# A change to a kernel

A Trainium2 kernel in raw Bass. Each change is traced through the code before it is run; then its result is given, and at the end why.

## The inputs

From the reference program:

~~~python
D_MODEL = 1024
BATCH = 1
SEQ = 512
DEPTH = 1
DEC_BATCH = 8
DEC_SEQ = 16
PAST_LEN = 1024
CHUNK = 64
GM_CHUNK = 128
GM_HEADS = 8
GM_HEAD_DIM = 128
GM_WIDTH = GM_HEADS * GM_HEAD_DIM
SSD_HEADS = 16
SSD_HEAD_DIM = 64
SSD_WIDTH = SSD_HEADS * SSD_HEAD_DIM
SSD_GROUPS = 2
SSD_STATE = 128
CONV_W = 4
CONV_DIM = SSD_WIDTH + 2 * SSD_GROUPS * SSD_STATE
D_MIX = GM_WIDTH + SSD_WIDTH
D_IN_PROJ = 2 * GM_WIDTH + SSD_WIDTH + CONV_DIM + SSD_HEADS
D_FF = 2816
N_MOD = 9
EPS = 1e-6
kernel_name = "hymba_gmlp_ssd_macaron_adaln_stream"
_drawn_inputs = setup_inputs
def setup_inputs(seed: int = 0) -> dict:
    key = jax.random.key(seed)
    ks = jax.random.split(key, 25)
    f32 = jnp.float32
    def nrm(k, shape, s):
        return jax.random.normal(k, shape, f32) * s
    dt0 = jnp.exp(jax.random.uniform(ks[17], (DEPTH, SSD_HEADS), f32, math.log(1e-3), math.log(1e-1)))
    return {
        "x_prompt": nrm(ks[0], (BATCH, SEQ, D_MODEL), 1.0),
        "x_sample": nrm(ks[1], (DEC_BATCH, DEC_SEQ, D_MODEL), 1.0),
        "state_ssm": nrm(ks[2], (DEPTH, DEC_BATCH, SSD_HEADS, SSD_HEAD_DIM, SSD_STATE), 0.1),
        "state_conv": nrm(ks[3], (DEPTH, DEC_BATCH, CONV_W - 1, CONV_DIM), 0.5),
        "c_prompt": nrm(ks[4], (BATCH, D_MODEL), 1.0),
        "c_sample": nrm(ks[5], (DEC_BATCH, D_MODEL), 1.0),
        "w_ada": nrm(ks[6], (DEPTH, D_MODEL, N_MOD * D_MODEL), 0.5 * D_MODEL ** -0.5),
        "b_ada": nrm(ks[7], (DEPTH, N_MOD * D_MODEL), 0.02),
        "norm_g": 1.0 + nrm(ks[8], (DEPTH, 3, D_MODEL), 0.02),
        "ffn_w1": nrm(ks[9], (DEPTH, 2, D_MODEL, 2 * D_FF), D_MODEL ** -0.5),
        "ffn_w2": nrm(ks[10], (DEPTH, 2, D_FF, D_MODEL), D_FF ** -0.5),
        "w_in": nrm(ks[11], (DEPTH, D_MODEL, D_IN_PROJ), D_MODEL ** -0.5),
        "gm_norm_g": 1.0 + nrm(ks[12], (DEPTH, GM_WIDTH), 0.02),
        "gm_ws": nrm(ks[13], (DEPTH, GM_HEADS, GM_CHUNK, GM_CHUNK), GM_CHUNK ** -0.5),
        "gm_b": 1.0 + nrm(ks[14], (DEPTH, GM_HEADS, GM_CHUNK), 0.02),
        "conv_w": nrm(ks[15], (DEPTH, CONV_W, CONV_DIM), CONV_W ** -0.5),
        "conv_b": nrm(ks[16], (DEPTH, CONV_DIM), 0.02),
        "dt_bias": dt0 + jnp.log(-jnp.expm1(-dt0)),
        "a_log": jnp.log(jax.random.uniform(ks[18], (DEPTH, SSD_HEADS), f32, 1.0, 16.0)),
        "d_skip": 1.0 + nrm(ks[19], (DEPTH, SSD_HEADS), 0.1),
        "ssd_norm_g": 1.0 + nrm(ks[20], (DEPTH, SSD_WIDTH), 0.02),
        "w_out": nrm(ks[21], (DEPTH, D_MIX, D_MODEL), D_MIX ** -0.5),
        "final_norm_g": 1.0 + nrm(ks[22], (D_MODEL,), 0.02),
        "w_ada_final": nrm(ks[23], (D_MODEL, 2 * D_MODEL), 0.5 * D_MODEL ** -0.5),
        "b_ada_final": nrm(ks[24], (2 * D_MODEL,), 0.02),
    }
def setup_inputs(seed=0):
    import zlib
    import numpy as np
    out = dict(_drawn_inputs(seed))
    spreads = {}
    factors = {'gm_norm_g': 8.398,
     'gm_b': 46.035,
     'd_skip': 5.295,
     'ssd_norm_g': 32.939,
     'final_norm_g': 2.875,
     'b_ada_final': 2.833}
    for name, (base, spread) in spreads.items():
        noise = np.random.default_rng([zlib.crc32(name.encode()), seed]).standard_normal(out[name].shape)
        drawn = base * np.exp(spread * noise) if base else spread * noise
        out[name] = __import__('jax').numpy.asarray(drawn.astype(out[name].dtype))
    for name, factor in factors.items():
        out[name] = (out[name] * factor).astype(out[name].dtype)
    return out
~~~

## The kernel

This version passes the check below. Parts that the changes do not touch are left out, as marked.

~~~python
from contextlib import ExitStack
import concourse.bass as bass
from concourse import mybir
F32 = mybir.dt.float32
F32R = mybir.dt.float32r
ACT = mybir.ActivationFunctionType
ALU = mybir.AluOpType
AX = mybir.AxisListType
P = 128
D_MODEL = 1024
SEQ = 512
DEC_BATCH = 8
DEC_SEQ = 16
TOK = SEQ + DEC_BATCH * DEC_SEQ
HALF = TOK // 2
BANK = 512
TT = TOK // P
ST = TT - 1
KD = D_MODEL // P
NSTR = 1 + DEC_BATCH
GRP = TOK // DEC_SEQ
D_FF = 2816
FF_TILES = D_FF // P
PARTS = (4, 4, 4, 4, 3, 3)
PART0 = (0, 4, 8, 12, 16, 19)
PLAIN = 2
KQ = KD // 2
WB = KQ * P
SLOTS = 7
# ... lines 30 to 44 left out
MODT = (N_MOD + 2) * KD
# ... lines 46 to 60 left out
PAIR = 2 * DEC_SEQ
ADA_COLS = 2 * P
ADA_FIRST = 2 * D_MODEL // ADA_COLS
# ... lines 64 to 66 left out
FIRST_ROWS = {0: (1,), 1: (2, 3), 2: (4,), 3: (5,), 4: (6,), 5: (7,)}
FIRST_COLS = {0: (0, 1), 1: (2, 3), 3: (4, 5), 5: (6, 7)}
ADA_MAIN = N_MOD * D_MODEL // ADA_COLS
ADA_ALL = (N_MOD + 2) * D_MODEL // ADA_COLS
DUOS = (ADA_ALL - ADA_FIRST) // 2
DUO_GAP = (12, 14)
def trunk_program(nc, x_prompt, x_sample, state_ssm, state_conv, c_prompt, c_sample, w_ada, b_ada, norm_g,
# ... lines 74 to 83 left out
    xT = sb("xT", [P, KD * TOK])
    hn_hi = sb("hn_hi", [P, KD * TOK], F32R)
    hn_lo = sb("hn_lo", [P, KD * TOK], F32R)
# ... lines 87 to 93 left out
    modc = sb("modc", [P, MODT, NSTR])
    gate = sb("gate", [P, 3, KD * GRP])
    par = sb("par", [P, N_PAR])
    ident = sb("ident", [P, P])
    ones_mean = sb("ones_mean", [P, 1])
    ones = sb("ones", [P, P])
    upto = sb("upto", [P, 2, P])
    after = sb("after", [P, 2, P])
    after_r = sb("after_r", [P, 2, P], F32R)
    stream_of = sb("stream_of", [P, DEC_BATCH])
    rT = sb("rT", [P, TOK])
    ssum = sb("ssum", [P, TOK])
    sq = sb("sq", [P, TOK])
    tmp = [sb(f"tmp{i}", [P, TOK]) for i in range(2)]
    tms = [sb(f"tms{i}", [P, P]) for i in range(2)]
    xadd = sb("xadd", [P, TOK])
    eps_t = sb("eps_t", [P, 1])
    rcol = sb("rcol", [P, TT])
# ... lines 112 to 127 left out
    hid_hi = sb("hid_hi", [P, KQ * TOK], F32R, reg)
    hid_lo = sb("hid_lo", [P, KQ * TOK], F32R, reg)
# ... lines 130 to 197 left out
    y_row = sb("y_row", [P, TT, D_MODEL], stack=reg)
    reg.close()
    acc = [ps("acc0", 2 * BANK), ps("acc1", 2 * BANK)]
    pB = ps("pB", 2 * BANK)
    pC = ps("pC", 2 * BANK)
# ... lines 203 to 218 left out
    d_mm, d_row, d_tr, d_sum = sem("d_mm"), sem("d_row"), sem("d_tr"), sem("d_sum")
    ch_mm, ch_row, ch_tr, ch_sum = (
        sem("ch_mm"), sem("ch_row"), sem("ch_tr"), sem("ch_sum"))
    mod_ready = sem("mod_ready")
# ... lines 223 to 227 left out
    blk_hi, blk_lo, blk_done, s_sum = sem("blk_hi"), sem("blk_lo"), sem("blk_done"), sem("s_sum")
    snap, c_sum, silu_done, hidp_done, down_used = (
# ... lines 230 to 232 left out
    x_ready = sem("x_ready")
    hhi_ready, hid_ready = sem("hhi_ready"), sem("hid_ready")
    sq_ready, sq_added = sem("sq_ready"), sem("sq_added")
    rms_mm, rms_sqrt, rcol_ready, r_tr, rinv_ready = (
        sem("rms_mm"), sem("rms_sqrt"), sem("rcol_ready"), sem("r_tr"), sem("rinv_ready"))
    rs_ready, ssum_zero = sem("rs_ready"), sem("ssum_zero")
    half_done, xhalf_ready, sqhalf_ready = sem("half_done"), sem("xhalf_ready"), sem("sqhalf_ready")
    prod_ready, tms_ready = sem("prod_ready"), sem("tms_ready")
# ... lines 241 to 272 left out
    z_tr, z_rowed, row_done, y_out = sem("z_tr"), sem("z_rowed"), sem("row_done"), sem("y_out")
# ... lines 274 to 277 left out
    def tile(t, f):
        return t[:, bass.ds(f * TOK, TOK)]
    def kxn(w, k, n):
        return w[:, 0:k * n].rearrange("p (k n) -> p k n", n=n)
    def mod40(q, f):
        g = gate[:, q, bass.ds(f * GRP, GRP)]
        return g.rearrange("p (h g) -> p h g", h=2).unsqueeze(3).broadcast_to([P, 2, GRP // 2, DEC_SEQ])
# ... lines 285 to 287 left out
        return ap[:, h * HALF:(h + 1) * HALF]
    def wd_of(s, t):
        c, g = divmod(s, SSD_G)
# ... lines 291 to 300 stand in the diff
    def by_stream(ap, n=DEC_SEQ):
        return ap.rearrange("p (b t) -> p b t", t=n)
    ch_rows = [pC[:, i * BANK:i * BANK + ADA_COLS] for i in range(2)]
    q_rows = [pB[:, q * ADA_COLS:(q + 1) * ADA_COLS] for q in range(2)]
    q_cols = [pB[:, BANK + q * 2 * P:BANK + (q + 1) * 2 * P] for q in range(2)]
    ch_cols = [pB[:, i * BANK:i * BANK + 2 * NSTR] for i in range(2)]
    xdt, xds = sq[:, 0:HG * HDIM], xadd[:, 0:HG * HDIM]
# ... lines 308 to 359 left out
    N_PAIR = FF_TILES
    PART_OF = [part for part, kh in enumerate(PARTS) for _ in range(kh)]
    BLK_PAIR, BLK_DOWN, JOB_PAIR, JOB_DOWN, JOB_END = [], [], [], [], []
    for part, kh in enumerate(PARTS):
# ... lines 364 to 370 left out
    NB, JOBS = JOB_END[-1], len(JOB_END)
    SLOT_OF, RAW0 = ((0, 1, 2, 3, 6, 4, 5), (4, 5, 6, 0, 1, 2, 3)), (0, 1)
    FIRST_ROLES = (0, 5, 2, 1, 4, 3, 6)
    BLOCK = {}
# ... lines 375 to 377 left out
    for part, b in enumerate(BLK_DOWN):
# ... lines 379 to 381 left out
    def job_of(b):
        kind, p, j = BLOCK[b]
# ... lines 384 to 395 left out
    def source_of(fi, b):
        kind, p, j = BLOCK[b]
        w = raw[raw_of(fi, job_of(b))]
        if kind == "down":
            c = j % KQ
            return w[:, 0:PARTS[p] * WB].rearrange("p (k n) -> p k n", n=WB)[:, :, c * P:(c + 1) * P]
        if kind == "plain":
            c = (0, 2, 1, 3)[j] if p == 0 else j
            return w[:, c * WB:(c + 1) * WB]
        return (w[:, 0:WB], w[:, 2 * WB:3 * WB], s2w[:, :], w[:, 3 * WB:4 * WB], s1w[:, :], w[:, WB:2 * WB],
                w[:, 0:WB])[j]
    def slot_as(fi, b, lo):
# ... lines 408 to 413 stand in the diff
        return fi * (N_PAIR - PLAIN) + p - PLAIN
    def third_beside(fi, part):
        return fi == 1 and PARTS[part] == KQ - 1
    LOWS_BESIDE = ((0,), (), (), (1,), (2,), (3,), (4,), (5, 6, 7))
    def down_halves(fi, part, d):
        if d == 2 and third_beside(fi, part):
            p = PART0[part] + PARTS[part] - 1
# ... lines 421 to 459 left out
    def after_first(i):
        return not isinstance(i, int) or i > 0
    def evacuated(eng, n, i=0):
# ... lines 463 to 469 stand in the diff
            eng.wait_ge(s, v)
    block = top.enter_context(nc.Block())
    @block.sync
    def _(sp):
        def first_col(col):
            return col if isinstance(col, int) else sp.snap(col)
        def load_unit(n, i, rows, col):
            col = first_col(col)
            wait(sp, wlo_done, n - 1 + i * 2)
            if isinstance(i, int) and n < 2:
                sp.wait_ge(blk_lo, JOB_END[JOBS - 2])
            k = KD
            sp.dma_start(kxn(wraw[n % 2], k, P), rows[:, :, bass.ds(col, P)]).then_inc(w_in_sb[n % 2], 16)
        def load_duo(duo, js=range(2)):
            m = ADA_FIRST + 2 * duo
            src, c = (wada, m) if m < ADA_MAIN else (wadaf, m - ADA_MAIN)
            if duo == DUO_GAP[0] + 1:
                sp.wait_ge(blk_done, BLK_DOWN[-1])
# ... lines 488 to 724 left out
    def _(pe):
        mm = nc.tensor.matmul
        def unit(n, i, hi, lo, k_ready, ks=None):
            p, kt = n % 2, KD
            wh, wl = (kxn(weights(n, i, t, kt * P), kt, P) for t in range(2))
            ks = range(kt) if ks is None else ks
# ... lines 731 to 742 left out
        def unit_by_halves(n, i, hi, lo, k_ready):
            p, kt = n % 2, KD
# ... lines 745 to 747 left out
            for h in range(2):
# ... lines 749 to 754 left out
                if h == 0:
                    last.then_inc(half_done, 1)
# ... lines 757 to 763 left out
        def two_units(n, k_ready):
            for k in range(KD):
# ... lines 766 to 769 left out
                for d in range(2):
                    unit(n + d, 0, hn_hi, hn_lo, lambda k: None, ks=(k,))
        def hn_wait(m):
            return lambda k: pe.wait_ge(hn_ready, m * KD + k + 1)
# ... lines 774 to 788 stand in the diff
                        pe.wait_ge(sqhalf_ready, j + 1)
                    elif c == HALF // P:
                        pe.wait_ge(sq_ready, m * KD)
                    last = mm(out[:, c * P:(c + 1) * P], sq[:, c * P:(c + 1) * P],
                              ones_mean[:, 0:1].broadcast_to([P, P]), start=False, stop=(c >= ST - 1))
            last.then_inc(rms_mm, 1)
        def spread_r(m):
            pe.wait_ge(rcol_ready, m + 1)
            out = pC if m else acc[0]
            for c in (ST, *range(ST)):
                last = nc.tensor.transpose(out[:, c * P:(c + 1) * P], rcol[:, c:c + 1].broadcast_to([P, P]), ident[:, :])
                if c == ST:
                    last.then_inc(r_tr, 1)
            last.then_inc(r_tr, 1)
        def to_tokens(out, src, used, v):
            wait(pe, used, v)
# ... lines 805 to 877 left out
        def plain_first(fi):
            g = fi * NB
            order = [j // 2 + KQ * (j % 2) for j in range(KD)] if fi else FIRST_TILE
            rows, cols = (FIRST_ROWS, FIRST_COLS) if fi == 0 else ({}, {})
# ... lines 882 to 923 left out
        def product(fi, b, out, block, first, groups=None):
# ... lines 925 to 970 left out
        def first_downs(fi, part):
            b, kt, third = fi * NB + BLK_DOWN[part], PARTS[part], third_beside(fi, part)
            other = kt - 1 if kt == KQ - 1 else kt - 2
            pe.wait_ge(hid_ready, fi * N_PAIR + PART0[part] + kt - 1)
            for stretch in range(2):
                for d in range(3 if third else 2):
                    end = other if d else kt - 1
                    ks = range(end, kt) if stretch else range(end)
# ... lines 979 to 981 left out
                    if 0 in ks:
                        pe.wait_ge(blk_lo, b + d + 1)
                        if d == 0:
                            wait(pe, down_used, (fi * len(PARTS) + part) * KD)
                        elif d == 1:
                            pe.wait_ge(c_sum, 3 * (wino_before(fi, PART0[part] + kt - 1) + 1))
                    elif d == 0:
                        pe.wait_ge(hid_ready, fi * N_PAIR + PART0[part] + kt)
# ... lines 990 to 993 left out
                    for k, t, h in left:
                        last = mm(a[h], w[t // 2][:, k, :],
                                  (hid_hi, hid_lo)[t % 2][:, k * TOK + h * HALF:k * TOK + (h + 1) * HALF],
# ... lines 997 to 1020 stand in the diff
            pe.wait_ge(blk_lo, fi * NB + b + 1)
            if d == 1:
                pe.wait_ge(c_sum, 3 * (wino_before(fi, PART0[part] + kt - 1) + 1))
            else:
                wait(pe, down_used, before + max(d - 1 - int(third_beside(fi, part) and d < 5), 0))
            halves_first = part == len(PARTS) - 1 and d == KD - 1
            w = [slot_as(fi, b, lo) for lo in range(2)]
# ... lines 1028 to 1039 stand in the diff
                          (hid_hi, hid_lo)[t % 2][:, k * TOK + h * HALF:k * TOK + (h + 1) * HALF],
                          start=(k == 0 and t == 0), stop=(k == kt - 1 and t == 2))
                if halves_first and h == 0 and k == kt - 1 and t == 2:
                    last.then_inc(half_done, 1)
            last.then_inc(blk_done, 1)
        def ffn(fi):
            cols = None
            for part, kh in enumerate(PARTS):
                for p in range(PART0[part], PART0[part] + kh):
# ... lines 1049 to 1056 left out
                    cols = DUO_ROWS[fi].get(p)
                    if cols is not None:
                        duo_rows(cols)
# ... lines 1060 to 1065 stand in the diff
                    down(fi, part, d)
                    if d == 0:
                        duo_cols(cols)
# ... lines 1069 to 1076 left out
        pe.wait_ge(d_sum, DUO_GAP[0])
# ... lines 1078 to 1299 left out
        for d in range(2):
            unit(U_OG + d, 0, gm_hi, gm_lo, lambda k: pe.wait_ge(gm_ready, KD - 1), ks=range(KD - 1))
# ... lines 1302 to 1313 left out
        def oy(i):
            for d in range(2):
                unit(U_OY + d, i, hn_hi, hn_lo, lambda k: pe.wait_ge(yfm_split, k + 1))
        repeat(pe, None, 0, 0, KD // 2 - 1, oy)
        unit(U_OY + KD - 2, 0, hn_hi, hn_lo, lambda k: None)
        unit_by_halves(U_OY + KD - 1, 0, hn_hi, hn_lo, lambda k: None)
        mean_square(3)
        spread_r(3)
# ... lines 1322 to 1334 stand in the diff
        A = nc.scalar.activation
        def hi(n, i=0):
            if isinstance(i, int) and n + 2 * i >= U_END:
# ... lines 1338 to 1340 left out
            if isinstance(i, int) and n < 2:
                act.wait_ge(blk_done, NB - 3 + n)
            if not isinstance(i, int) or n + 2 * i not in (U_X + 2, U_OG + 2):
                wait(act, unit_done, i * 2 + (n - 1))
            A(weights(n, i, 0, w), wraw[p][:, 0:w], ACT.Copy).then_inc(whi_done, 1)
        def done(n, i=0):
            act.wait_ge(unit_done, i * 2 + (n + 1))
        def blk(fi, b):
            if b >= NB:
                return
            kind, p, j = BLOCK[b]
            if kind == "wino" and j in S_AT:
                act.wait_ge(s_sum, 4 * wino_before(fi, p) + (FIRST_S_AT if p == PLAIN else S_AT)[j])
            elif fi == 0 and kind == "plain" and p == 0:
                act.wait_ge(first_in[j // 2], 32)
# ... lines 1356 to 1362 stand in the diff
        def rms_root(m):
            act.wait_ge(rms_mm, m)
            A(rcol[:, :], pC[:, 0:TOK].rearrange("p (c x) -> p c x", x=P)[:, :, 0], ACT.Sqrt, bias=eps_t[:, 0:1]
              ).then_inc(rms_sqrt, 1)
        def copy_r(m):
            src = pC if m else acc[0]
            act.wait_ge(r_tr, 2 * m + 1)
            A(rT[:, SEQ:TOK], src[:, SEQ:TOK], ACT.Copy).then_inc(rs_ready, 1)
            act.wait_ge(r_tr, 2 * m + 2)
# ... lines 1372 to 1385 stand in the diff
            act.wait_ge(x_ready, ready)
            A(half_of(sq, 1), half_of(tile(xT, KD - 1), 1), ACT.Square).then_inc(sq_ready, 1)
        def norm(m, hn0, shift):
            for f in range(KD):
                b = modc[:, shift + f, 0:1]
                act.wait_ge(prod_ready, prod0[0] + f + 1)
                act.wait_ge(tms_ready, tms0[0] + f + 1)
                A(tile(hn_hi, f), tmp[f % 2][:, :], ACT.Identity, bias=b).then_inc(nhi_ready, 1)
# ... lines 1394 to 1396 left out
        def shifted(fi, order, j, shift):
            t, k = hn_f(order[j])[:, 0:SEQ], shift + order[j]
            act.wait_ge(prod_ready, prod0[0] + j + 1)
            if fi == 0:
                act.wait_ge(mod_ready, j // 2 + 1)
            A(t, t, ACT.Identity, bias=modc[:, k, 0:1], scale=modc[:, KD + k, 0:1]).then_inc(hnf_ready, 1)
        def high(fi, order, j):
            act.wait_ge(hnf_ready, fi * KD + j + 1)
            act.wait_ge(tms_ready, tms0[0] + j + 1)
            A(tile(hn_hi, order[j]), hn_f(order[j]), ACT.Copy).then_inc(nhi_ready, 1)
# ... lines 1407 to 1509 left out
        def wino_pair(fi, p):
# ... lines 1511 to 1549 left out
            if p == PLAIN:
                if p in DUO_ROWS[fi]:
                    duo_row(DUO_ROWS[fi][p])
                act.wait_ge(c_sum, 3 * n + 1)
                snapshot("s0", x_bank[(p + 1) % 2], SLOTS + 1)
            else:
                act.wait_ge(c_sum, 3 * (n + 1))
            A(silg[:, 0:HALF], c11, ACT.Silu)
            act.wait_ge(blk_done, fi * NB + b + 7)
            A(silg[:, HALF:TOK], x, ACT.Silu).then_inc(silu_done, 1)
# ... lines 1560 to 1562 left out
        def ffn(fi, squares):
            last_part = len(PARTS) - 1
            for part, kh in enumerate(PARTS):
# ... lines 1566 to 1571 left out
                        duo_row(DUO_ROWS[fi][p])
                if part == last_part and fi == 0:
                    act.wait_ge(setup_in, 16 * (7 + 3))
# ... lines 1575 to 1599 stand in the diff
        blk(0, 4)
        ffn(0, 0)
        rms_root(1)
        copy_r(1)
        act.wait_ge(mod_ready, 5)
# ... lines 1605 to 1609 left out
        A(stT[:, :, :], pB[:, BANK:BANK + CT * 24].rearrange("p (j r) -> p j r", r=24), ACT.Copy).then_inc(st_done, 1)
        done(U_X)
        A(split2(sq[0:2 * QUAD, :]), halves(pC)[0:2 * QUAD], ACT.Copy).then_inc(dt_rowed, 1)
        def softplus():
# ... lines 1614 to 1616 left out
            A(dt_e[:, :], dt_e[:, :], ACT.Ln, bias=1.0).then_inc(dt_e_ready, 1)
# ... lines 1618 to 1687 left out
        def make_bblk(g):
            act.wait_ge(*((seg_done, TT * SSD_G) if g else (st_mm, ST * SSD_G)))
            for b in range(DEC_BATCH):
                last = A(bblk[g][:, b * NSTATE:(b + 1) * NSTATE], btm[:, ST, g * P:(g + 1) * P], ACT.Copy,
                         scale=stream_of[:, b:b + 1])
# ... lines 1693 to 1774 left out
        for f in range(KD):
            act.wait_ge(yp_ready, f + 1)
            A(tile(hn_hi, f), tmp[f % 2][:, :], ACT.Copy).then_inc(yhi_ready, 1)
# ... lines 1778 to 1781 left out
        for f in range(KD):
            if f:
                hi(U_OY + f + 1)
            wait(act, sq_added, ADDED0[3] + f)
# ... lines 1786 to 1790 left out
            act.wait_ge(x_ready, x0[0] + f + 1)
            A(sq[:, :], tile(xT, f), ACT.Square).then_inc(sq_ready, 1)
        x0[0] += KD
        rms_root(3)
        blk(1, 3)
        copy_r(3)
        norm_ffn(6 * KD)
        for q in range(2):
# ... lines 1799 to 1807 stand in the diff
        st = Steps(dve, dve_step)
        def lo(n, i=0):
            if isinstance(i, int) and n + 2 * i >= U_END:
# ... lines 1811 to 1817 left out
        def add_gated(n, i, f, q, count_x):
# ... lines 1819 to 1826 left out
            if count_x:
                ins.then_inc(x_ready, 1)
# ... lines 1829 to 1838 left out
        def add_samples(x):
            return V.tensor_tensor(out=x[:, SEQ:TOK], in0=x[:, SEQ:TOK], in1=xadd[:, SEQ:TOK], op=ALU.add)
        def add_gated_by_halves(m, a, q, finished, used, after_first_half):
            x = tile(xT, KD - 1)
            dve.wait_ge(half_done, LAST_SQUARE[m] + 1)
            gated_prompt(x, a, q, KD - 1, 0, HALF).then_inc(xhalf_ready, 1)
            after_first_half()
            dve.wait_ge(*finished)
            gated_samples(a, q, KD - 1)
            gated_prompt(x, a, q, KD - 1, HALF, SEQ).then_inc(used[0], 1)
            dve.wait_ge(*used)
            add_samples(x).then_inc(x_ready, 1)
# ... lines 1851 to 1875 left out
        def blk(fi, b):
            if b >= NB:
                return
            kind, p, j = BLOCK[b]
            w = raw[raw_of(fi, job_of(b))]
            if kind == "wino":
                n = wino_before(fi, p)
                first_sums(fi, b)
                if j == 1 and p > PLAIN:
                    third_sum(fi, b)
                if j == 3:
                    dve.wait_ge(s_sum, 4 * n + 3)
                    dve.wait_ge(blk_lo, fi * NB + b - 2)
                    s_add(w[:, 0:WB], w[:, WB:2 * WB], s2w[:, :], ALU.subtract)
            dve.wait_ge(blk_hi, fi * NB + b + 1)
            V.tensor_tensor(out=slot_as(fi, b, 1), in0=source_of(fi, b), in1=slot_as(fi, b, 0).bitcast(F32),
                            op=ALU.subtract).then_inc(blk_lo, 1)
            if kind == "wino":
                last_low[j] = fi * NB + b + 1
        def add_square(k, square=sq):
            dve.wait_ge(sq_ready, k + 1)
            V.tensor_tensor(out=ssum[:, :], in0=ssum[:, :], in1=square[:, :], op=ALU.add).then_inc(sq_added, 1)
        def r_of(m):
            dve.wait_ge(rms_sqrt, m + 1)
            V.reciprocal(out=rcol[:, :], in_=rcol[:, :]).then_inc(rcol_ready, 1)
# ... lines 1901 to 1907 left out
        def first_samples(j):
            f = FIRST_TILE[j]
            tv = by_stream(hn_f(f)[:, SEQ:TOK])
            scale, shift = (modc[:, q + f, 1:NSTR].unsqueeze(2).broadcast_to([P, DEC_BATCH, DEC_SEQ]) for q in (KD, 0))
# ... lines 1912 to 1974 left out
        V.tensor_reduce(out=quadsum[:, :], in_=ident[:, :].rearrange("p (q c) -> p c q", c=QUAD),
                        axis=AX.X, op=ALU.add).then_inc(quads_done, 1)
# ... lines 1977 to 1985 left out
        def duo_sum(duo):
# ... lines 1987 to 1990 left out
            bias = b_col[:, base:base + 4].rearrange("p (j t) -> p j t", t=2).unsqueeze(3)
# ... lines 1992 to 2087 left out
        def wino_pair(fi, p, cols):
# ... lines 2089 to 2115 left out
            V.tensor_tensor(out=c22, in0=snaps["s2"], in1=snaps["p7"], op=ALU.add).then_inc(c_sum, 1)
            blk(fi, b + 11)
            if p > PLAIN:
                dve.wait_ge(blk_done, fi * NB + b + 6)
                dve.wait_ge(hidp_done, fi * N_PAIR + p)
                V.tensor_tensor(out=c11, in0=snaps["s0"], in1=w_bank, op=ALU.add).then_inc(c_sum, 1)
            blk(fi, b + 12)
            first_sums(fi, b + 14)
            dve.wait_ge(silu_done, fi * N_PAIR + p + 1)
            dve.wait_ge(c_sum, 3 * n + 2 + int(p == PLAIN))
# ... lines 2126 to 2128 left out
        def down(fi, part, d, q, between):
            b, last = fi * NB + BLK_DOWN[part] + d, part == len(PARTS) - 1
            used = (down_used, (fi * len(PARTS) + part) * KD + d + 1)
            a = down_halves(fi, part, d)
# ... lines 2133 to 2139 stand in the diff
            gated_samples(a, q, d)
            gated_prompt(x, a, q, d, 0, HALF)
            gated_prompt(x, a, q, d, HALF, SEQ).then_inc(down_used, 1)
            dve.wait_ge(*used)
            ins = add_samples(x)
            if last:
# ... lines 2146 to 2151 stand in the diff
                for p in range(PART0[part], PART0[part] + kh):
                    if p < PLAIN:
                        plain_pair(fi, p)
# ... lines 2155 to 2160 left out
                if part == 0 and fi == 0:
                    dve.wait_ge(d_sum, 2)
                    spread_gate(0, 0.5)
                if part == 2 and fi == 1:
                    dve.wait_ge(d_sum, DUOS)
# ... lines 2166 to 2185 stand in the diff
                        duo_sum(cols)
                        cols = None
                    if part == len(PARTS) - 1 and d == 2 and fi == 0:
                        dve.wait_ge(d_sum, DUO_GAP[0])
                        spread_gate(1, 1.0)
                        v = modc[:, 3 * KD:4 * KD, :]
# ... lines 2192 to 2195 left out
                        ins.then_inc(mod_ready, 1)
# ... lines 2197 to 2204 left out
        V.tensor_tensor(out=dtw[:, :, QUAD:2 * QUAD], in0=dtw_raw[:, :, :],
                        in1=dtw[:, :, 0:QUAD].bitcast(F32), op=ALU.subtract).then_inc(dtw_ready, 1)
# ... lines 2207 to 2303 left out
        V.tensor_tensor(out=dt_er[:, :], in0=dt_a[:, :], in1=dt_z, op=ALU.subtract).then_inc(dta_lo, 1)
# ... lines 2305 to 2337 left out
        def make_cblk(g):
            C = bcf[:, SSD_G + g, SEQ:TOK].rearrange("p (q t) -> p q t", t=PAIR)
            rows = cblk[g].rearrange("p (q t) -> p q t", t=2 * PAIR)
# ... lines 2341 to 2401 left out
        for kind, src in enumerate((pB, pC)):
# ... lines 2403 to 2407 left out
        def v_norm(h, between=None):
# ... lines 2409 to 2428 left out
        def gm_out(h):
            bias = gm_bias[:, bass.ds(h * P, P)]
# ... lines 2431 to 2482 left out
        for f in range(KD):
# ... lines 2484 to 2490 left out
            if f:
                lo(U_OY + f + 1)
            add_gated(U_OY + f, 0, f, 1, True)
            add_square(2 * KD + f)
        r_of(3)
        blk(1, 3)
# ... lines 2497 to 2517 stand in the diff
           "d_skip", "ssd_norm_g", "w_out", "final_norm_g", "w_ada_final", "b_ada_final")
_OUTPUTS = (("y_prompt", (1, SEQ, D_MODEL)), ("y_sample", (DEC_BATCH, DEC_SEQ, D_MODEL)),
            ("ssm_prompt", (1, 1, HEADS, HDIM, NSTATE)), ("conv_prompt", (1, 1, CONV_W - 1, CONV_DIM)),
            ("ssm_sample", (1, DEC_BATCH, HEADS, HDIM, NSTATE)),
            ("conv_sample", (1, DEC_BATCH, CONV_W - 1, CONV_DIM)),
            ("gm_v_sample", (1, DEC_BATCH, DEC_SEQ, D_MODEL)))
# ... lines 2524 to 2538 left out
~~~

## The check

Each version is built for the chip and then run in the instruction-level simulator with its race detector on. The run must end, and the outputs must be finite and agree with the reference within bounds. A version can fail by a data race, a semaphore race, a deadlock, NaN or inf, wrong values, a read of memory that it has not written, or a refusal by the build. The simulator fills memory that was never written with NaN and refuses most reads of bytes that still belong to an earlier tile.

## Change 1, to the kernel above

~~~diff
--- before.py
+++ after.py
@@ -291,10 +291,16 @@
         h0 = c * HEADS + g * HG
         return dict(out=wd[t][:, :, :], in0=upto[:, int(c == ST), :].unsqueeze(1).broadcast_to([P, HG, P]),
                     in1=dt_hl[t][:, h0:h0 + HG].bitcast(F32).unsqueeze(2).broadcast_to([P, HG, P]), op=ALU.mult)
-    HALF_ROWS = [(h, c) for h in range(2) for c in range(ST)] + [(h, ST) for h in range(2)]
-    z_bank_of = lambda f: pC if f == KD - 1 else pB
+    SPLIT = 2 * P
+    LATE = ST - 1
+    LATE_ROWS = [(h, c) for c in (2, 3, ST) for h in range(2)]
+    HALF_ROWS = LATE_ROWS + [(h, c) for h in range(2) for c in range(2)]
+    banks = [t[:, i * BANK:(i + 1) * BANK] for t in (acc[0], acc[1], pB, pC) for i in range(2)]
+    LATE_BANK = (2, 3, 4, 5, 6, 1, 0, 7)
+    EARLY_BANK = (4, 5)
+    z_bank_out, sum_bank = banks[2], banks[3]
     R_TURNS = 8
-    shift_rows = acc
+    shift_rows = (acc[0], pC)
     sh_wide = sraw[1][:, 0:D_MODEL]
     def by_group(ap3):
         return ap3.rearrange("p h (g t) -> p h g t", t=DEC_SEQ)
@@ -408,6 +414,8 @@
         kind, p, j = BLOCK[b]
         if kind != "down":
             return slot_of(fi, b, lo, WB)
+        if fi == 1 and b == NB - 1:
+            return hn_lo[:, lo * PARTS[p] * P:(lo + 1) * PARTS[p] * P].rearrange("p (k n) -> p k n", n=P)
         return slot_of(fi, b, lo, PARTS[p] * P).rearrange("p (k n) -> p k n", n=P)
     S_AT, FIRST_S_AT = {1: 2, 2: 3, 4: 1, 6: 4}, {1: 3, 2: 2, 4: 1, 6: 4}
     def wino_before(fi, p):
@@ -463,7 +471,7 @@
         eng.wait_ge(acc_free[n % 2], i + (n // 2 + 1))
     def all_evacuated(eng, p, n):
         eng.wait_ge(acc_free[p], (n + 1 - p) // 2)
-    LAST_SQUARE = {1: 0, 3: 1, 4: 2}
+    LAST_SQUARE = {1: 0, 3: 1}
     ADDED0 = (0, 0, KD - 1, 2 * KD - 1, 3 * KD - 2)
     def wait(eng, s, v):
         if not isinstance(v, int) or v > 0:
@@ -774,15 +782,10 @@
         def mean_square(m):
             out = pC
             j = LAST_SQUARE.get(m)
-            pe.wait_ge(sq_added, ADDED0[m] + KD - (j is not None) - (m == 4))
+            pe.wait_ge(sq_added, ADDED0[m] + KD - (j is not None))
             for c in range(TT):
                 last = mm(out[:, c * P:(c + 1) * P], ssum[:, c * P:(c + 1) * P], ones_mean[:, 0:1].broadcast_to([P, P]),
                           start=(c in (0, ST)), stop=(j is None and c >= ST - 1))
-            if m == 4:
-                pe.wait_ge(sq_ready, m * KD - 1)
-                for c in range(TT):
-                    mm(out[:, c * P:(c + 1) * P], rT[:, c * P:(c + 1) * P], ones_mean[:, 0:1].broadcast_to([P, P]),
-                       start=False, stop=False)
             if j is not None:
                 for c in range(TT):
                     if c == 0:
@@ -997,24 +1000,101 @@
                                   start=(k == 0 and t == 0), stop=(k == kt - 1 and t == 2))
                     if kt - 1 in ks:
                         last.then_inc(blk_done, 1)
-        TURNS = {3: {12: 0}, 4: {12: 1}, 5: {6: 2}, 6: {0: 3, 12: 4}, 7: {9: 5}}
-        def z_tile(f):
+        def late_z(f):
             pe.wait_ge(prod_ready, 3 * KD + f + 1)
             pe.wait_ge(tms_ready, 3 * KD + f + 2)
-            if f == KD - 1:
-                pe.wait_ge(rms_sqrt, 5)
-            else:
-                wait(pe, z_rowed, f)
-            for c in range(TT):
-                last = nc.tensor.transpose(z_bank_of(f)[:, c * P:(c + 1) * P], tmp[f % 2][:, c * P:(c + 1) * P],
+            if f == 0:
+                pe.wait_ge(down_used, (2 * len(PARTS) - 1) * KD + LATE_BANK.index(2) + 1)
+            wait(pe, z_rowed, f)
+            for i in range(LATE):
+                last = nc.tensor.transpose(z_bank_out[:, i * P:(i + 1) * P], tmp[f % 2][:, SPLIT + i * P:SPLIT + (i + 1) * P],
                                            ident[:, :])
             last.then_inc(z_tr, 1)
-        def shift_row(kind, fs=range(KD)):
-            pe.wait_ge(down_used, 2 * len(PARTS) * KD - 1 + kind)
-            for f in fs:
+        def early_z(f):
+            pe.wait_ge(prod_ready, 4 * KD + f + 1)
+            pe.wait_ge(z_rowed, KD + f)
+            for i in range(2):
+                last = nc.tensor.transpose(z_bank_out[:, i * P:(i + 1) * P], tmp[f % 2][:, i * P:(i + 1) * P], ident[:, :])
+            last.then_inc(z_tr, 1)
+        def token_sums(c0, n, added, squared):
+            pe.wait_ge(sq_added, added)
+            for i in range(n):
+                mm(sum_bank[:, i * P:(i + 1) * P], ssum[:, (c0 + i) * P:(c0 + i + 1) * P],
+                   ones_mean[:, 0:1].broadcast_to([P, P]), start=(i == 0), stop=False)
+            pe.wait_ge(sq_ready, squared)
+            for i in range(n):
+                last = mm(sum_bank[:, i * P:(i + 1) * P], sq[:, (c0 + i) * P:(c0 + i + 1) * P],
+                          ones_mean[:, 0:1].broadcast_to([P, P]), start=False, stop=(i == n - 1))
+            last.then_inc(rms_mm, 1)
+        def shift_row(kind):
+            for f in range(KD):
                 v = sh_wide[:, f * P:(f + 1) * P] if kind else modc[:, 9 * KD + f, 0:1].broadcast_to([P, P])
                 last = nc.tensor.transpose(shift_rows[kind][:, f * P:(f + 1) * P], v, ident[:, :])
             last.then_inc(r_tr, 1)
+        def last_downs():
+            part = len(PARTS) - 1
+            b, kt, ready = NB + BLK_DOWN[part], PARTS[part], N_PAIR + PART0[part]
+            used0 = (2 * len(PARTS) - 1) * KD
+            def down_of(d, ks, a, c, n):
+                w = [slot_as(1, BLK_DOWN[part] + d, lo) for lo in range(2)]
+                for k in ks:
+                    for t in range(3):
+                        last = mm(a[:, 0:n], w[t // 2][:, k, :], (hid_hi, hid_lo)[t % 2][:, k * TOK + c:k * TOK + c + n],
+                                  start=(k == 0 and t == 0), stop=(k == kt - 1 and t == 2))
+                return last
+            def late(d, ks):
+                return down_of(d, ks, banks[LATE_BANK[d]], SPLIT, TOK - SPLIT)
+            def early(d):
+                if d < 2:
+                    pe.wait_ge(down_used, used0 + LATE_BANK.index(EARLY_BANK[d]) + 1)
+                else:
+                    pe.wait_ge(x_ready, 3 * KD + d - 1)
+                down_of(d, range(kt), banks[EARLY_BANK[d % 2]], 0, SPLIT).then_inc(half_done, 1)
+            pe.wait_ge(hid_ready, ready + kt - 1)
+            pe.wait_ge(down_used, used0)
+            pe.wait_ge(d_sum, DUOS)
+            for d in range(5):
+                pe.wait_ge(blk_lo, b + d + 1)
+                late(d, range(kt - 1))
+            pe.wait_ge(hid_ready, ready + kt)
+            for d in range(5):
+                late(d, (kt - 1,)).then_inc(blk_done, 1)
+            pe.wait_ge(c_sum, 3 * (wino_before(1, N_PAIR - 1) + 1))
+            pe.wait_ge(silu_done, 2 * N_PAIR)
+            for d in range(5, KD):
+                pe.wait_ge(blk_lo, b + d + 1)
+                late(d, range(kt)).then_inc(blk_done, 1)
+                for f in ((0,), (1, 2), (3,))[d - 5]:
+                    late_z(f)
+            early(0)
+            late_z(4)
+            early(1)
+            late_z(5)
+            late_z(6)
+            pe.wait_ge(mod_ready, 6)
+            pe.wait_ge(down_used, used0 + LATE_BANK.index(0) + 1)
+            shift_row(0)
+            late_z(7)
+            early(2)
+            pe.wait_ge(down_used, used0 + 4)
+            token_sums(2, LATE, ADDED0[4] + KD - 1, 4 * KD)
+            pe.wait_ge(down_used, used0 + KD)
+            shift_row(1)
+            early(3)
+            early(4)
+            early_z(0)
+            early_z(1)
+            early(5)
+            early_z(2)
+            early(6)
+            early_z(3)
+            early_z(4)
+            early(7)
+            early_z(5)
+            early_z(6)
+            pe.wait_ge(rms_sqrt, 5)
+            token_sums(0, 2, ADDED0[4] + 2 * (KD - 1), 5 * KD)
+            early_z(7)
         def down(fi, part, d):
             b, kt, a = BLK_DOWN[part] + d, PARTS[part], down_halves(fi, part, d)
             before = (fi * len(PARTS) + part) * KD
@@ -1028,12 +1108,7 @@
             ks = [(k, t, h) for k in range(kt) for t in range(3) for h in range(2)]
             if halves_first:
                 ks.sort(key=lambda x: x[2])
-            turned = {}
-            if fi == 1 and part == len(PARTS) - 1 and d > 2:
-                turned = TURNS[d]
-            for j, (k, t, h) in enumerate(ks):
-                if j in turned:
-                    z_tile(turned[j])
+            for k, t, h in ks:
                 if d == 0 and t == 0 and h == 0 and k in (0, kt - 1):
                     pe.wait_ge(hid_ready, fi * N_PAIR + PART0[part] + (kt if k else kt - 1))
                 last = mm(a[h], w[t // 2][:, k, :],
@@ -1060,6 +1135,9 @@
                     if fi == 1 and p == 0:
                         duo_cols(DUO_GAP[1])
                         duo_cols(DUO_GAP[1] + 1)
+                if fi == 1 and part == len(PARTS) - 1:
+                    last_downs()
+                    continue
                 if cols is None:
                     first_downs(fi, part)
                 for d in range(2 + int(third_beside(fi, part)) if cols is None else 0, KD):
@@ -1322,13 +1400,6 @@
         for q in range(2):
             duo_rows(DUO_GAP[1] + q)
         ffn(1)
-        mean_square(4)
-        pe.wait_ge(mod_ready, 6)
-        shift_row(0, range(KD // 2))
-        z_tile(KD - 2)
-        z_tile(KD - 1)
-        shift_row(0, range(KD // 2, KD))
-        shift_row(1)
     @block.scalar
     def _(act):
         st = Steps(act, act_step)
@@ -1356,7 +1427,7 @@
             else:
                 act.wait_ge(raw_in[raw_of(fi, job_of(b))], raw_count(fi, job_of(b)))
             if b >= SLOTS:
-                act.wait_ge(blk_done, fi * NB + b - SLOTS + 1)
+                act.wait_ge(blk_done, fi * NB + b - SLOTS + 1 - int(fi == 1 and b == NB - 1))
             elif fi:
                 act.wait_ge(unit_done, U_OY if b < 3 else U_END)
             A(slot_as(fi, b, 0), source_of(fi, b), ACT.Copy).then_inc(blk_hi, 1)
@@ -1372,14 +1443,58 @@
             A(rT[:, 0:SEQ], src[:, 0:SEQ], ACT.Copy).then_inc(rinv_ready, 1)
         def sqrt_table():
             A(warm[:, :], eps_t[:, :], ACT.Sqrt)
-        def z_prompt(f):
+        def late_prompt(f):
             wait(act, z_tr, f - 1)
-            A(tmp[f % 2][:, 0:SEQ], xT[:, f * TOK:f * TOK + SEQ], ACT.Copy, scale=modc[:, 10 * KD + f, 0:1]
+            A(tmp[f % 2][:, SPLIT:SEQ], xT[:, f * TOK + SPLIT:f * TOK + SEQ], ACT.Copy, scale=modc[:, 10 * KD + f, 0:1]
               ).then_inc(prod_ready, 1)
-        def z_row(f):
+        def late_row(f):
             act.wait_ge(z_tr, f + 1)
-            A(y_row[:, :, f * P:(f + 1) * P], z_bank_of(f)[:, 0:TOK].rearrange("p (c n) -> p c n", c=TT), ACT.Copy
+            A(y_row[:, 2:TT, f * P:(f + 1) * P], z_bank_out[:, 0:LATE * P].rearrange("p (c n) -> p c n", c=LATE), ACT.Copy
               ).then_inc(z_rowed, 1)
+        def late_square(d):
+            wait(act, sq_added, ADDED0[4] + d - 1)
+            act.wait_ge(x_ready, 2 * KD + d + 1)
+            A((rT, sq)[d % 2][:, SPLIT:TOK], xT[:, d * TOK + SPLIT:(d + 1) * TOK], ACT.Square).then_inc(sq_ready, 1)
+        def early_prompt(f):
+            if f >= 2:
+                act.wait_ge(z_tr, KD + f - 1)
+            A(tmp[f % 2][:, 0:SPLIT], xT[:, f * TOK:f * TOK + SPLIT], ACT.Copy, scale=modc[:, 10 * KD + f, 0:1]
+              ).then_inc(prod_ready, 1)
+        def early_row(f):
+            act.wait_ge(z_tr, KD + f + 1)
+            A(y_row[:, 0:2, f * P:(f + 1) * P], z_bank_out[:, 0:SPLIT].rearrange("p (c n) -> p c n", c=2), ACT.Copy
+              ).then_inc(z_rowed, 1)
+        def early_square(d):
+            act.wait_ge(x_ready, 3 * KD + d + 1)
+            if d >= 2:
+                act.wait_ge(sq_added, ADDED0[4] + KD - 2 + d)
+            A((rT, sq)[d % 2][:, 0:SPLIT], xT[:, d * TOK:d * TOK + SPLIT], ACT.Square).then_inc(sq_ready, 1)
+        def token_root(n, c0, m):
+            act.wait_ge(rms_mm, m)
+            A(rcol[:, c0:c0 + n], sum_bank[:, 0:n * P].rearrange("p (c x) -> p c x", x=P)[:, :, 0], ACT.Sqrt,
+              bias=eps_t[:, 0:1]).then_inc(rms_sqrt, 1)
+        def last_downs():
+            blk(1, NB - 1)
+            act.wait_ge(mod_ready, 6)
+            for d in range(KD):
+                late_square(d)
+                if d >= 2:
+                    late_row(d - 2)
+                late_prompt(d)
+            late_row(6)
+            early_square(0)
+            early_prompt(0)
+            late_row(7)
+            early_square(1)
+            early_prompt(1)
+            token_root(LATE, 2, 4)
+            for d in range(2, KD):
+                early_square(d)
+                early_row(d - 2)
+                early_prompt(d)
+            early_row(6)
+            token_root(2, 0, 5)
+            early_row(7)
         def last_square(m, ready):
             act.wait_ge(xhalf_ready, LAST_SQUARE[m] + 1)
             A(half_of(sq, 0), half_of(tile(xT, KD - 1), 0), ACT.Square).then_inc(sqhalf_ready, 1)
@@ -1575,25 +1690,21 @@
                     st.done(A(vecs[:, 1, :], vecs[:, 1, :], ACT.Exp))
                 if part == last_part:
                     sqrt_table()
+                if part == last_part and fi == 1:
+                    last_downs()
+                    continue
                 for d in range(KD):
                     blk(fi, BLK_DOWN[part] + d + 7)
                     if part < last_part:
                         continue
                     if fi == 0 and d in (5, 6):
                         hi(d - 5)
-                    if fi == 1 and d > 2:
-                        for n in {3: (0,), 4: (1, 2), 5: (3,), 6: (4,), 7: (5,)}[d]:
-                            z_row(n)
                     wait(act, sq_added, squares + d - fi)
                     if d == KD - 1:
-                        last_square((1, 4)[fi], x0[0] + d + 1)
+                        last_square(1, x0[0] + d + 1)
                         continue
                     act.wait_ge(x_ready, x0[0] + d + 1)
-                    A((rT if fi == 1 and d % 2 == 0 else sq)[:, :], tile(xT, d), ACT.Square).then_inc(sq_ready, 1)
-                    if fi == 1:
-                        if d == 0:
-                            act.wait_ge(mod_ready, 6)
-                        z_prompt(d)
+                    A(sq[:, :], tile(xT, d), ACT.Square).then_inc(sq_ready, 1)
             x0[0] += KD
         x0 = [0]
         norm_first()
@@ -1799,9 +1910,6 @@
             duo_row(DUO_GAP[1] + q)
         blk(1, 4)
         ffn(1, ADDED0[4])
-        rms_root(4)
-        z_row(KD - 2)
-        z_row(KD - 1)
     @block.vector
     def _(dve):
         V = nc.vector
@@ -2133,7 +2241,7 @@
             if last:
                 wait(dve, x_ready, 2 * KD * fi + d)
             if last and d == KD - 1:
-                add_gated_by_halves((1, 4)[fi], a, q, (blk_done, b + 1), used, between)
+                add_gated_by_halves(1, a, q, (blk_done, b + 1), used, between)
                 return
             dve.wait_ge(blk_done, b + 1)
             x = tile(xT, d)
@@ -2146,6 +2254,56 @@
                 ins.then_inc(x_ready, 1)
             else:
                 st.done(ins)
+        def part_square(k, square, a, b):
+            dve.wait_ge(sq_ready, k + 1)
+            V.tensor_tensor(out=ssum[:, a:b], in0=ssum[:, a:b], in1=square[:, a:b], op=ALU.add).then_inc(sq_added, 1)
+        def rows(c, a, b):
+            return V.scalar_tensor_tensor(out=y_row[:, c, a:b], in0=y_row[:, c, a:b], scalar=rcol[:, c:c + 1],
+                                          in1=shift_rows[int(c == ST)][:, a:b], op0=ALU.mult, op1=ALU.add)
+        def rows_of(hc):
+            for h, c in hc:
+                rows(c, h * BANK, (h + 1) * BANK).then_inc(row_done, 1)
+        def token_r(c0, n, m):
+            dve.wait_ge(rms_sqrt, m)
+            V.reciprocal(out=rcol[:, c0:c0 + n], in_=rcol[:, c0:c0 + n]).then_inc(rcol_ready, 1)
+            dve.wait_ge(rcol_ready, m)
+        def last_downs(q):
+            part = len(PARTS) - 1
+            b, used0 = NB + BLK_DOWN[part], (2 * len(PARTS) - 1) * KD
+            for d in range(KD):
+                a, x = banks[LATE_BANK[d]], tile(xT, d)
+                n = SEQ - SPLIT
+                dve.wait_ge(x_ready, 2 * KD + d)
+                dve.wait_ge(blk_done, b + d + 1)
+                g = gate[:, q, (d + 1) * GRP - DEC_BATCH:(d + 1) * GRP].unsqueeze(2).broadcast_to([P, DEC_BATCH, DEC_SEQ])
+                V.tensor_tensor(out=by_stream(xadd[:, SEQ:TOK]), in0=by_stream(a[:, n:n + P]), in1=g, op=ALU.mult)
+                V.scalar_tensor_tensor(out=x[:, SPLIT:SEQ], in0=a[:, 0:n], scalar=gate[:, q, d * GRP:d * GRP + 1],
+                                       in1=x[:, SPLIT:SEQ], op0=ALU.mult, op1=ALU.add).then_inc(down_used, 1)
+                dve.wait_ge(down_used, used0 + d + 1)
+                add_samples(x).then_inc(x_ready, 1)
+                if d == 0:
+                    blk(1, NB - 1)
+                if d:
+                    part_square(3 * KD + d - 1, (rT, sq)[(d - 1) % 2], SPLIT, TOK)
+            for d in range(KD):
+                a, x = banks[EARLY_BANK[d % 2]], tile(xT, d)
+                dve.wait_ge(x_ready, 3 * KD + d)
+                dve.wait_ge(half_done, len(LAST_SQUARE) + d + 1)
+                V.scalar_tensor_tensor(out=x[:, 0:SPLIT], in0=a[:, 0:SPLIT], scalar=gate[:, q, d * GRP:d * GRP + 1],
+                                       in1=x[:, 0:SPLIT], op0=ALU.mult, op1=ALU.add).then_inc(x_ready, 1)
+                if d:
+                    part_square(4 * KD + d - 1, (rT, sq)[(d - 1) % 2], 0, SPLIT)
+                if d == 3:
+                    token_r(2, LATE, 5)
+                    dve.wait_ge(r_tr, R_TURNS + 2)
+                    dve.wait_ge(z_rowed, KD)
+                if 3 <= d < 6:
+                    rows_of(LATE_ROWS[2 * (d - 3):2 * (d - 2)])
+            token_r(0, 2, 6)
+            dve.wait_ge(z_rowed, KD + KD // 2)
+            rows_of(HALF_ROWS[6:8])
+            dve.wait_ge(z_rowed, 2 * KD)
+            rows_of(HALF_ROWS[8:10])
         def ffn(fi, q, sq0):
             cols = None
             for part, kh in enumerate(PARTS):
@@ -2166,20 +2324,13 @@
                     norm_scale(R_FINAL, 10 * KD).then_inc(mod_ready, 1)
                 if part == len(PARTS) - 1:
                     dve.wait_ge(ssum_zero, 1 + 2 * fi)
+                if part == len(PARTS) - 1 and fi == 1:
+                    last_downs(q)
+                    continue
                 for d in range(KD):
                     down(fi, part, d, q, lambda: add_square(sq0 + KD - 2 - fi, sq))
-                    if part == len(PARTS) - 1 and fi == 1:
-                        if d == KD - 1:
-                            dve.wait_ge(x_ready, 2 * KD + d + 1)
-                            dve.wait_ge(z_tr, d - 1)
-                            V.tensor_scalar(out=tmp[d % 2][:, 0:SEQ], in0=xT[:, d * TOK:d * TOK + SEQ],
-                                            scalar1=modc[:, 10 * KD + d, 0:1], scalar2=None, op0=ALU.mult
-                                            ).then_inc(prod_ready, 1)
                     if part == len(PARTS) - 1 and 0 < d < KD - 1:
-                        if fi == 0:
-                            add_square(sq0 + d - 1)
-                        elif d < KD - 2:
-                            add_square(sq0 + d - 1, (rT, sq)[(d - 1) % 2])
+                        add_square(sq0 + d - 1)
                     for n in LOWS_BESIDE[d] if third_beside(fi, part) else (d,):
                         blk(fi, BLK_DOWN[part] + n + 7)
                     if d == 0 and cols is not None:
@@ -2497,21 +2648,6 @@
         norm_ffn(3)
         blk(1, 4)
         ffn(1, 2, 3 * KD)
-        r_of(4)
-        dve.wait_ge(rcol_ready, 5)
-        def rows(c, a, b):
-            return V.scalar_tensor_tensor(out=y_row[:, c, a:b], in0=y_row[:, c, a:b], scalar=rcol[:, c:c + 1],
-                                          in1=shift_rows[int(c == ST)][:, a:b], op0=ALU.mult, op1=ALU.add)
-        for n, (h, c) in enumerate(HALF_ROWS):
-            if n == 0:
-                dve.wait_ge(r_tr, R_TURNS + 1)
-                dve.wait_ge(z_rowed, KD // 2)
-            if n == ST:
-                dve.wait_ge(r_tr, R_TURNS + 2)
-                dve.wait_ge(z_rowed, KD)
-            if n == 2 * ST:
-                dve.wait_ge(r_tr, R_TURNS + 3)
-            rows(c, h * BANK, (h + 1) * BANK).then_inc(row_done, 1)
     top.close()
 _INPUTS = ("x_prompt", "x_sample", "state_ssm", "state_conv", "c_prompt", "c_sample", "w_ada", "b_ada", "norm_g",
            "ffn_w1", "ffn_w2", "w_in", "gm_norm_g", "gm_ws", "gm_b", "conv_w", "conv_b", "dt_bias", "a_log",
~~~

### Trace

**Step 1. The hunks.**
- Constants: `HALF_ROWS` is reordered to six late rows and four early ones. `banks` names eight PSUM banks: acc[0] = 0,1; acc[1] = 2,3; pB = 4,5; pC = 6,7. `LATE_BANK`, `EARLY_BANK`, `z_bank_out` = 2, `sum_bank` = 3 and `shift_rows` = (acc[0], pC) are new.
- `slot_as`: block NB-1 of fi 1 moves to `hn_lo`.
- `LAST_SQUARE` loses m = 4, and `mean_square` loses its m = 4 branch.
- PE: `late_z`, `early_z`, `token_sums`, `shift_row` and `last_downs` replace the turned downs. Semaphores: z_tr, half_done, rms_mm, blk_done, r_tr.
- ACT: late and early squares, prompts and rows, plus `token_root`. The blk wait is one lower for NB-1.
- DVE: `part_square`, `rows_of`, `token_r`, `last_downs`. Tail code is removed on all three engines.

**Step 2. Block NB-1 in hn_lo.** Can ACT write `hn_lo` while pair 21 still reads it? The wait becomes NB + (NB-1) - 7 + 1 - 1 = 2NB-8. Eight down blocks end the list, so that count means every product of pair 21 is done. The two slots take columns 0..383 and 384..767. PE reads them after `blk_lo` b+8, and DVE makes the low after its d = 0 update, which needs only `blk_done` b+1. No cycle and no overlap appear.

**Step 3. Late banks.** Downs 0..4 go to banks 2,3,4,5,6 after `hid_ready` for pair 20, `down_used` 88 and `blk_lo` b+d+1. Banks 1,0,7 come after `c_sum` and `silu_done`. Are banks 3..6 still read by pair 21's sums? `blk(fi, b + 11)`, which is down 4, follows the c22 sum in DVE order, so bank 6 has some cover. The bank map of a pair is left out, so this stays open.

**Step 4. PSUM reuse afterwards.**
- `late_z(0)` waits `down_used` 88+1, the drain of bank 2. Later ones wait `z_rowed` f.
- `early(0)` waits 88+3 and `early(1)` 88+4, the drains of banks 4 and 5. `early(2)` waits x_ready 25, which is DVE's early update 0. `early(7)` waits 30, update 5.
- `shift_row(0)` waits 95, so banks 1 and 0 are drained. `shift_row(1)` waits 96, so banks 6 and 7 are drained.
- `token_sums` uses bank 3 after 92. The second call waits `rms_sqrt` 5, the first read of that bank.

In `token_sums` only i = 0 has start, which clears the bank's bits. By the Trainium skill's page on PSUM, the other columns then overwrite and the squares accumulate. These accesses are ordered.

**Step 5. Counts.** x_ready starts at 16, late brings 24, early 32. half_done was 2 and DVE waits `len(LAST_SQUARE) + d + 1` = 3..10. sq_added starts at 22; seven late adds give 29, the first `token_sums` value, and seven early adds give 36, the second. sq_ready goes 24, 32, 40. prod_ready goes 24, 32, 40. rms_mm reaches 4 and 5; rms_sqrt and rcol_ready reach 5 and 6. r_tr reaches 8+2, which is what DVE waits for. All agree.

**Step 6. Deadlock.** DVE early d = 3 waits rms_sqrt 5. ACT gives it after `early_prompt(1)`, once PE has passed `early(2)` and `token_sums`; those need x_ready 25 and sq_ready 32, both earlier. A middle trip: `early_z(4)` waits z_rowed 12, from `early_row(3)` at ACT d = 5. That needs x_ready 30 from DVE d = 5, which needs `early(5)`, already issued. The last: `early_z(7)` needs z_rowed 15 from `early_row(6)`, placed before the second `token_root`. No cycle.

**Step 7. Square buffers.** `early_square(2)` rewrites rT after sq_added 28+2 = 30, the add of early square 0. `early_square(3)` waits 31, the add of square 1. The first two write columns 0..255, while the late readers use 256 on. `tmp` is split the same way, and `early_prompt(2)` waits z_tr 9. Write-after-read is covered.

**Step 8. The ssum chain on DVE.** Each `part_square` reads and rewrites `ssum[:, a:b]`. Is the previous write complete before the next read? In the late loop, between two calls there is `dve.wait_ge(down_used, used0 + d + 1)` on an instruction issued after the previous `part_square`. VectorE is strict FIFO, so that orders them.

In the early loop at d = 2 the waits are x_ready 26, half_done 5 and sq_ready 34. x_ready 26 is raised by the update of d = 1, issued before the `part_square` of d = 1. half_done 5 comes from PE `early(2)`, which waited x_ready 25. sq_ready 34 comes from `early_square(1)`, which waits x_ready 26 and, with `if d >= 2` false, no new sq_added. Nothing waits for sq_added 30.

At d = 3, sq_ready 35 comes from `early_square(2)`, which waited 30, while the previous add is 31. At d = 5, sq_ready 37 comes from `early_square(4)`, which waited 32, while the previous add is 33. With two buffers the ACT wait always lags one add. Only 3 to 4 is covered, through `dve.wait_ge(rcol_ready, m)`.

**Step 9. Does the engine order it anyway?** The Trainium skill's VectorE page says that the DRAIN does not make a same-engine read-after-write safe, and that a semaphore or one intervening DVE op removes the staleness it measured. Here the x update lies between, so silicon values would probably be right. A detector that goes by semaphores is stricter. The kernel's own style points that way: `xadd` is written, another op follows, and `dve.wait_ge(*used)` still stands before `add_samples`. The fi = 0 chain is covered too, since its single buffer makes ACT wait for each add.

**Step 10. Rows and output.** Rows c = 2,3,4 run at d = 3,4,5 after z_rowed 8 and r_tr 10. `HALF_ROWS[6:8]` is h = 0, c = 0,1 after z_rowed 12, and `[8:10]` is h = 1 after 16. The output DMAs are left out; the list still has ten entries with one `row_done` each.

**Step 11. Weighing.** Counts, banks and cycles close, apart from the unseen pair bank map. The one printed hole is the early `ssum` read-modify-write chain, whose consecutive adds have no completion wait between them. It exists on every schedule and is met at early d = 2. The forecast is a data race report on `ssum`. The doubt is whether the detector counts this same-engine pair with an instruction between.

Verdict before the run: it fails with a data race (chance of passing: 39 in 100).

### Result

The version failed with a data race.

~~~text
RaceCondition: Single-core race (core 0)
READ(ssum) without proper synchronization with prior op WRITE(ssum) which is DVE instruction #1754, but this READ is only synchronized with DVE instructions through #1753.
Prior Instruction I-17056 : DVE TensorTensor wait:S[sq_ready]>=33 out=[dt.float32@ssum_set:[[640, 128], [1, 256]]] in=[dt.float32@ssum_set:[[640, 128], [1, 256]], dt.float32@rT_set:[[640, 128], [1, 256]]] op=AluOpType.add  update:S[sq_added]++1
Current Instruction I-17061 : DVE TensorTensor wait:S[sq_ready]>=34 out=[dt.float32@ssum_set:[[640, 128], [1, 256]]] in=[dt.float32@ssum_set:[[640, 128], [1, 256]], dt.float32@sq_set:[[640, 128], [1, 256]]] op=AluOpType.add  update:S[sq_added]++1
~~~

## Trying a fix

Step 8 found this fault: I-17061 with `sq_ready` >= 34 is the early d = 2 `part_square`, I-17056 with 33 is that of d = 1. `sq_added` 30 marks the earlier add complete; the repair waits for it on DVE.

~~~diff
--- before.py
+++ after.py
@@ -2293,4 +2293,5 @@
                                        in1=x[:, 0:SPLIT], op0=ALU.mult, op1=ALU.add).then_inc(x_ready, 1)
                 if d:
+                    dve.wait_ge(sq_added, ADDED0[4] + KD - 2 + d)
                     part_square(4 * KD + d - 1, (rT, sq)[(d - 1) % 2], 0, SPLIT)
                 if d == 3:
~~~

The wait asks for 28 + d: 29 at d = 1, which the late adds already gave, then 30 to 35, each raised by the add just before it in DVE order. So every early add follows its predecessor's completion, and no cycle can arise. The late loop already has `down_used`. What remains is a second fault hidden behind this one, in the row tail or in left-out lines such as the output DMAs. Chance of passing: 83 in 100.

The patched version passed the check.

The run confirms that the wait on `sq_added` closes the reported race and that nothing else then fails the check; the patched version was not run on a chip. The patch cures the fault. The wait is redundant at d = 1, where no early add precedes, and at d = 4, where `rcol_ready` already covers the add. It gives up no part of the change, and no other printed place needs mending.

## Why change 1 failed

The deciding rule is the message's: on DVE a same-engine read needs a wait or an explicit drain that covers the earlier write. Before the change the adds of `ffn` had that in `down`: its `dve.wait_ge(*used)` waits for an increment issued after the previous add. The early loop has no such wait. In the fi = 0 chain `wait(act, sq_added, squares + d - fi)` protects too. There it is the printed cover of the last add, which `add_gated_by_halves` makes before its own `dve.wait_ge(*used)`.

On the chip the Trainium skill's VectorE page reports that one intervening DVE op removes the measured staleness. The `x` update stands between the adds, so probably only the checker objects (not run). The same page says AWS's compiler treats such a read as needing a semaphore.

The trace in hindsight. The forecast was right. Step 8 decided it: "Nothing waits for sq_added 30" names the missing wait. Step 9 left open whether the detector counts a pair with an instruction between; the result settles that it does. Recounted and holding: 22 + 7 = 29 and 22 + 14 = 36 in step 5, the waits of 30 and 31 in step 7, and the 3 to 4 cover through `rcol_ready` in step 8. Step 3's bank doubt and step 10's output DMAs rested on left-out lines; the patched version keeps both unchanged and passes, so the check found no fault there. The trace named no second fault.

To carry over. When a running sum on one engine is fed from two alternating buffers, check that some wait before each add covers the previous add itself; a producer that waits for buffer reuse lags one add behind.
